# A change to a kernel

A Trainium2 kernel in Tile. Each change is traced through the code before it is run; then its result is given, and at the end why.

## The inputs

From the reference program:

~~~python
D_MODEL = 1024
BATCH = 1
SEQ = 1024
DEPTH = 1
DEC_BATCH = 8
DEC_SEQ = 1
PAST_LEN = 8192
PAGE_SIZE = 128
MIX_WIDTH = 2 * D_MODEL
CONV_CH = MIX_WIDTH // 2
CONV_GROUPS = 16
SHORT_CONV_W = 3
SSM_CH = MIX_WIDTH - CONV_CH
SSM_HEAD_DIM = 64
SSM_HEADS = SSM_CH // SSM_HEAD_DIM
SSM_GROUPS = 2
SSM_STATE = 128
SSM_CONV_W = 4
SSM_CHUNK = 128
XBC_CH = SSM_CH + 2 * SSM_GROUPS * SSM_STATE
IN_COLS = 3 * CONV_CH + SSM_CH + XBC_CH + SSM_HEADS
D_FF = 4 * D_MODEL
ALPHA = (2 * DEPTH) ** 0.25
BETA = (8 * DEPTH) ** -0.25
LN_EPS = 1e-5
RMS_EPS = 1e-5
kernel_name = 'hymba_style_shortconv_mamba2_deepnorm_adaln_step'
_first_inputs = setup_inputs
_narrow_inputs = setup_inputs
~~~

The reference program's inputs, by name, type and shape:

~~~text
x_prompt: float32 [1, 1024, 1024]
x_sample: float32 [8, 1, 1024]
state_conv: float32 [1, 8, 2, 1024]
state_ssm_conv: float32 [1, 8, 3, 1536]
state_ssm: float32 [1, 8, 16, 64, 128]
c_prompt: float32 [1, 1024]
c_sample: float32 [8, 1024]
w_ada: float32 [1, 1024, 6144]
b_ada: float32 [1, 6144]
w_in: float32 [1, 1024, 5648]
conv_w: float32 [1, 3, 1024]
conv_norm_w: float32 [1, 1024]
ssm_conv_w: float32 [1, 4, 1536]
ssm_conv_b: float32 [1, 1536]
dt_bias: float32 [1, 16]
a_log: float32 [1, 16]
d_skip: float32 [1, 16]
ssm_norm_w: float32 [1, 1024]
w_out: float32 [1, 2048, 1024]
ln1_g: float32 [1, 1024]
ln1_b: float32 [1, 1024]
w_up: float32 [1, 1024, 4096]
w_down: float32 [1, 4096, 1024]
ln2_g: float32 [1, 1024]
ln2_b: float32 [1, 1024]
~~~

## The kernel

This version passes the check below. Parts that the changes do not touch are left out, as marked.

~~~python
from contextlib import ExitStack
import numpy as np
import concourse.bacc as bacc
import concourse.bass as bass
import concourse.tile as tile
from concourse import mybir
from concourse.bass_utils import run_bass_kernel_spmd
F32 = mybir.dt.float32
F32R = mybir.dt.float32r
AF = mybir.ActivationFunctionType
ALU = mybir.AluOpType
PSUM = bass.MemoryType.PSUM
DRAM = bass.MemoryType.DRAM
P = 128
D = 1024
TP = 1024
NS = 8
T = TP + NS
NB = 3
BW = T // NB
KD = D // P
HEADS = 16
HD = 64
NST = 128
DFF = 4096
EPS = 1e-5
ALPHA = 2.0 ** 0.25
V_CONVW = 0
V_CNORM = V_CONVW + 24
V_SCW = V_CNORM + 8
V_SCB = V_SCW + 48
V_DSK = V_SCB + 12
V_SNORM = V_DSK + 8
V_G1 = V_SNORM + 8
V_B1 = V_G1 + 8
V_G2 = V_B1 + 8
V_B2 = V_G2 + 8
V_BADA = V_B2 + 8
NV = V_BADA + 48
M_SH1, M_SC1, M_G1, M_SH2, M_SC2, M_G2 = (8 * i for i in range(6))
MMB = 4
SLOTS = {"raw": 2, "whi": 2, "wlo": 2, "G": 2, "xg": 2, "yc": 2}
NFB = 2
NFA = (DFF // P - 6 * NFB) // 4
def blk(ap, lo, hi):
    return ap[:, lo * BW:hi * BW].rearrange("p (b n) -> p b n", n=BW)
def build(tc, ctx, a):
    nc = tc.nc
    dma = nc.sync.dma_start
    act = nc.scalar.activation
    ts = nc.vector.tensor_scalar
    tt = nc.vector.tensor_tensor
    stt = nc.vector.scalar_tensor_tensor
    mm = nc.tensor.matmul
    cp = ctx.enter_context(tc.tile_pool(name="cp", bufs=1))
    sp = ctx.enter_context(tc.tile_pool(name="sp", bufs=1))
    pm = ctx.enter_context(tc.tile_pool(name="pm", bufs=MMB, space=PSUM))
    pq = ctx.enter_context(tc.tile_pool(name="pq", bufs=7 - MMB, space=PSUM))
    dp = ctx.enter_context(tc.tile_pool(name="dp", bufs=1, space=DRAM))
    uid = [0]
    def nm(s):
        uid[0] += 1
        return f"{s}_{uid[0]}"
    def slab(tag, dt=F32):
        return sp.tile([P, T], dt, tag=tag, name=nm(tag), bufs=SLOTS.get(tag, 1))
    def tmp(w=T):
        return sp.tile([P, w], F32, tag="t", name=nm("t"), bufs=4)
    def psm():
        return pm.tile([P, 512], F32, tag="mm", name=nm("mm"))
    def psa():
        return pq.tile([P, 512], F32, tag="ada", name=nm("ada"), bufs=1)
    def pss():
        return pq.tile([P, 512], F32, tag="sm", name=nm("sm"))
    def const(name, shape):
        t = cp.tile(list(shape), F32, tag=name, name=name)
        dma(t, a[name])
        return t
    cs = const("cs", (P, KD, 32))
    vec = const("vec", (P, NV))
    sel = const("sel", (P, 18))
    bada = vec[:, V_BADA:V_BADA + 48]
    for t0 in (M_SC1, M_G1, M_SC2, M_G2):
        nc.vector.tensor_scalar_add(bada[:, t0:t0 + 8], bada[:, t0:t0 + 8], 1.0)
    eps = cp.tile([P, 1], F32, tag="eps", name="eps")
    nc.vector.memset(eps, EPS)
    def after(ins, first):
        tc.add_manual_dep(ins.ins, first.ins.name, mybir.DependencyInfo(
            mybir.DependencyClass.NoSync, mybir.DependencyReason.DATA), reason="table")
    def log_exp_tables():
        return tc.keep_in_program_order(nc.scalar.preload_act_table_set("natural_log_exp_and_others"))
    def rsqrt(y, v, w, tables=None):
        ins = act(y, v, AF.Ln)
        if tables is not None:
            after(ins, tables)
        act(y, y, AF.Exp, scale=-0.5)
        act(w, y, AF.Square)
        stt(w, w, -0.5, v, op0=ALU.mult, op1=ALU.mult)
        stt(y, w, 1.5, y, op0=ALU.add, op1=ALU.mult)
    def vc(base, j):
        return vec[:, base + j:base + j + 1]
    def wsplit(src, w=1024, tags=None):
        def part(tag, dt):
            if tags is None:
                return sp.tile([P, w], dt, tag=tag, name=nm(tag), bufs=2)
            tag = tags["raw whi wlo".split().index(tag)]
            return sp.tile([P, w], dt, tag=tag, name=nm(tag), bufs=SLOTS.get(tag, 1))
        raw = part("raw", F32)
        dma(raw, src)
        hi = part("whi", F32R)
        nc.scalar.copy(hi, raw)
        lo = part("wlo", F32R)
        tt(lo, raw, hi, op=ALU.subtract)
# ... lines 113 to 133 left out
    def prefetch():
        if order:
            name, *ix = order.pop(0)
            tags = ix.pop() if isinstance(ix[-1], tuple) else None
            src = a[name]
            for i in ix:
                src = src[i]
            ahead.append(((name, *ix), wsplit(src, 768 if name == "wdb" else 1024, tags)))
    def weights(*key):
        if not ahead:
            prefetch()
        got, w = ahead.pop(0)
        assert got == key, (got, key)
        prefetch()
        return w
    def split(src, thi, tlo):
        nc.scalar.copy(thi, src)
        tt(tlo, src, thi, op=ALU.subtract)
    def cols(ap, b):
        return ap[:, b * BW:(b + 1) * BW]
    def term(ps, w, x, i, n, b):
        ko, xh, xl = x
        w_h, w_l = (t[:, ko * P:(ko + 1) * P] for t in w)
        for q, (wt, xt) in enumerate(((w_h, xh), (w_h, xl), (w_l, xh))):
            mm(ps[:, :BW], wt, cols(xt, b), start=(i == 0 and q == 0), stop=(i == n - 1 and q == 2))
    def product(w, ks, evac, blocks=range(NB)):
        for b in blocks:
            ps = psm()
            for i, x in enumerate(ks):
                term(ps, w, x, i, len(ks), b)
            evac(b, ps[:, :BW])
            if not quiet[0]:
                next(background, None)
    mod = cp.tile([P, 48, 9], F32, tag="mod", name="mod")
    def ada_part(ps, kp, w):
        for g in range(4):
            k2, half_ = g % 2, g // 2
            c = k2 * 512 + half_ * 256
            mm(ps[32 * g:32 * g + 32, :256], cs[:, 2 * kp + k2, :], w[:, c:c + 256],
               start=(kp == 0), stop=(kp == KD // 2 - 1), tile_position=(0, 32 * g))
    def ada_out(ps, rows):
        sb = sp.tile([P, 256], F32, tag="asb", name=nm("asb"))
        nc.scalar.copy(sb, ps[:, :256])
        pt = pss()
        for q in range(4):
            c = (q % 2) * P
            mm(pt[:, q * 9:(q + 1) * 9], sb[:, c:c + P], sel[:, 9 * (q // 2):9 * (q // 2) + 9], start=True, stop=True)
        pt3 = pt[:, :36].rearrange("p (q c) -> p q c", c=9)
        for q0, q1, r in rows:
            tt(mod[:, r:r + q1 - q0, :], pt3[:, q0:q1, :],
               bada[:, r:r + q1 - q0].unsqueeze(2).to_broadcast([P, q1 - q0, 9]), op=ALU.add)
    def ada_load(n, kp, tag="aw"):
        w = slab(tag)[:, :1024]
        dma(w, a["wada"][n, kp])
        return w
    def ada_later():
        w = ada_load(4, 0)
        for i in range(32):
            yield
            yield
            yield
            n, kp = 4 + i // 4, i % 4
            if kp == 0:
                ps = psa()
            ada_part(ps, kp, w)
            if i < 31:
                w = ada_load(4 + (i + 1) // 4, (i + 1) % 4)
            if kp == 3:
                yield
                ada_out(ps, ((0, 4, (M_G1, M_SH2, M_SC2, M_G2)[(n - 4) // 2] + 4 * (n % 2)),))
    background = ada_later()
    quiet = [True]
    uh = [slab(f"U{2 * j}", F32R) for j in range(KD)]
    ul = [slab(f"U{2 * j + 1}", F32R) for j in range(KD)]
    stage = [f"C{i}" for i in range(4)] + ["yc", "yc", "yt", "st", "G", "G", "xg", "xg", "U14", "U15", "aw", "C0"]
    xin = []
    for q in range(4):
        ps = psa()
        for kp in range(4):
            ada_part(ps, kp, ada_load(q, kp, stage[4 * q + kp]))
        for j in (2 * q, 2 * q + 1):
            x = slab(f"S{j}")
            dma(x, a["xT"][j])
            xin.append(x)
        if q < 2:
            prefetch()
        ada_out(ps, ((0, 2, M_SH1 + 2 * q), (2, 4, M_SC1 + 2 * q)))
        for j in (2 * q, 2 * q + 1):
            x, s, b = xin[j], mod[:, M_SC1 + j], mod[:, M_SH1 + j]
            tt(x[:, TP:], x[:, TP:], s[:, 1:9], op=ALU.mult)
            ts(x[:, :TP], x[:, :TP], s[:, 0:1], b[:, 0:1], op0=ALU.mult, op1=ALU.add)
            tt(x[:, TP:], x[:, TP:], b[:, 1:9], op=ALU.add)
            split(x, uh[j], ul[j])
    wdt = sp.tile([P, KD * 16], F32, tag="cbm", name="wdt")
    dma(wdt, a["wdt"])
    tri = const("tri", (P, P))
    low = const("low", (P, P))
    ident = const("ident", (P, P))
    ones = const("ones", (P, P))
    half = const("half", (P, P))
    id16 = const("id16", (32, 16))
    dtv = const("dtv", (P, 34))
    sct = const("sct", (P, 8 * NS * 2))
    sst = const("sst", (P, 12 * NS * 3))
    ku = [(k, uh[k], ul[k]) for k in range(KD)]
    todo = []
    def project(m, evac):
        product(weights("win", m), ku, evac)
        if todo:
            todo.pop(0)()
    ncp = cp.tile([P, 8, 2], F32, tag="ncp", name="ncp")
    nsp = cp.tile([P, 12, 3], F32, tag="nsp", name="nsp")
    def padded(taps):
        w = taps - 1 + T + NS * taps
        t = tmp(w)
        nc.vector.memset(t[:, 0:taps - 1], 0.0)
        body = t[:, taps - 1:taps - 1 + T]
        tail = t[:, taps - 1 + T:w].rearrange("p (b k) -> p b k", k=taps)
        return t, w, body, tail
    def convolve(t, w, taps, tail, state, wt, out_p, out_s):
        nc.vector.tensor_copy(tail[:, :, 0:taps - 1], state)
        nc.vector.tensor_copy(tail[:, :, taps - 1], t[:, taps - 1 + TP:taps - 1 + T])
        n = w - taps + 1
        r = tmp(n)
        act(r, t[:, 0:n], AF.Copy, scale=wt(0))
        for k in range(1, taps):
            stt(r, t[:, k:k + n], wt(k), r, op0=ALU.mult, op1=ALU.add)
        nc.gpsimd.tensor_copy(out_p, t[:, TP:TP + taps - 1])
        nc.gpsimd.tensor_copy(out_s, tail[:, :, 1:taps])
        first = taps - 1 + T
        nc.vector.tensor_copy(r[:, TP:T], r[:, first:first + NS * taps].rearrange("p (b k) -> p b k", k=taps)[:, :, 0]
                              if first + NS * taps <= n else
                              r[:, first:first + (NS - 1) * taps + 1:taps])
        return r
    sst4 = sst.rearrange("p (i b k) -> p i b k", i=12, k=3)
    sct4 = sct.rearrange("p (i b k) -> p i b k", i=8, k=2)
    def xbc(i, dst):
        t, w, body, tail = padded(4)
        project(32 + i, lambda b, ps: nc.scalar.copy(cols(body, b), ps))
        xbc_conv(i, dst, t, w, tail)
    def xbc_conv(i, dst, t, w, tail):
        r = convolve(t, w, 4, tail, sst4[:, i], lambda k: vc(V_SCW + 12 * k, i), nsp[:, i], sst4[:, i])
        act(dst, r[:, :T], AF.Silu, bias=vc(V_SCB, i))
    bc = [slab(f"C{i}") for i in range(4)]
    xs = [slab(f"S{j}") for j in range(8)]
    pair0 = [(padded(4), weights("win", 40 + i)) for i in range(2)]
    banks = [(i, b, psm() if i == 0 or b == 0 else pss()) for i, b in ((0, 0), (0, 1), (0, 2), (1, 0), (1, 1), (1, 2))]
    for k in range(KD):
        for i, b, ps in banks:
            term(ps, pair0[i][1], ku[k], k, KD, b)
    for i, b, ps in banks:
        nc.scalar.copy(cols(pair0[i][0][2], b), ps[:, :BW])
    quiet[0] = False
    for i in range(2):
        t, w, body, tail = pair0[i][0]
        xbc_conv(8 + i, bc[i], t, w, tail)
    for i in range(2, 4):
        xbc(8 + i, bc[i])
    wdt3 = wdt.rearrange("p (k h) -> p k h", h=16)
    wds = sp.tile([P, KD, 32], F32R, tag="asb", name="wds")
    nc.scalar.copy(wds[:, :, 0:16], wdt3)
    tt(wds[:, :, 16:32], wdt3, wds[:, :, 0:16], op=ALU.subtract)
    dts = tmp()
    for b in range(NB):
        pd = psm()
        for k in range(KD):
            for q, x in enumerate((uh[k], ul[k])):
                mm(pd[:32, :BW], wds[:, k, :], cols(x, b), start=(k == 0 and q == 0), stop=(k == KD - 1 and q == 1))
        nc.scalar.copy(cols(dts[:32], b), pd[:32, :BW])
    NC = TP // P
    DW = NC * HEADS + NS
    def dt_rows(dst, src, bias):
        tt(dst, src[0], bias, op=ALU.add)
        tt(dst, dst, src[1], op=ALU.add)
    def small(tag, w=DW, dt=F32, p=P):
        return cp.tile([p, w], dt, tag=tag, name=tag)
    dt0 = small("dt0")
    nc.vector.memset(dt0, 0.0)
    dta = small("dta")
    dds = cp.tile([16, 2 * NS], F32, tag="dds", name="dds")
    acs = small("acs", 128)
    acd = dp.tile([P, P], F32, tag="acd", name="acd")
    e1d = dp.tile([2, NC * 8, P], F32, tag="e1d", name="e1d")
    e2, e3 = small("e2", 128), small("e3", 128)
    ddx = cp.tile([P, 8, 16], F32, tag="ddx", name="ddx")
    bcd = dp.tile([NS, 512], F32, tag="bcd", name="bcd")
    def dt_start():
        pt = pss()
        for c in range(NC):
            nc.tensor.transpose(pt[:, c * 32:(c + 1) * 32], dts[:32, c * P:(c + 1) * P], ident[:32, :32])
        p4 = pt[:, :256].rearrange("p (c q h) -> p c q h", q=2, h=16)
        dt_rows(dt0[:, :128].rearrange("p (c h) -> p c h", h=16), (p4[:, :, 0], p4[:, :, 1]),
                dtv[:, 0:16].unsqueeze(1).to_broadcast([P, NC, 16]))
        mm(pt[:16, 256:264], id16, dts[:32, TP:T], start=True, stop=True)
        tt(dt0[:16, 128:136], pt[:16, 256:264], dtv[:16, 32:33].to_broadcast([16, NS]), op=ALU.add)
        softplus()
        act(dtv, dtv, AF.Exp)
        stt(dta[:, :128].rearrange("p (c h) -> p c h", h=16), dt0[:, :128].rearrange("p (c h) -> p c h", h=16), -1.0,
            dtv[:, 16:32].unsqueeze(1).to_broadcast([P, NC, 16]), op0=ALU.mult, op1=ALU.mult)
        nc.vector.tensor_copy(dds[:, 0:NS], dt0[:16, 128:136])
        stt(dds[:, NS:], dt0[:16, 128:136], -1.0, dtv[:16, 33:34].to_broadcast([16, NS]), op0=ALU.mult, op1=ALU.mult)
        act(dds[:, NS:], dds[:, NS:], AF.Exp)
# ... lines 336 to 339 left out
        for dst, w in ((e2, low), (e3, ones)):
# ... lines 341 to 345 left out
        rows = tmp(2 * P)
# ... lines 347 to 353 left out
        pt = pss()
# ... lines 355 to 360 left out
        sel = tmp()
# ... lines 362 to 369 left out
        act(dt1, dt1, AF.Exp, scale=-1.0)
        ts(dt2, dt1, 2.0, None, op0=ALU.add)
        nc.vector.reciprocal(dt2, dt2)
        tt(dt1, dt1, dt2, op=ALU.mult)
        tt(dt2, dt1, dt1, op=ALU.mult)
# ... lines 375 to 379 left out
        tt(dt3, dt3, dt1, op=ALU.mult)
        ts(dt0, dt0, 0.0, None, op0=ALU.max)
        stt(dt0, dt3, 2.0, dt0, op0=ALU.mult, op1=ALU.add)
    wide = {}
    def sample_step(j):
        g = j // 4
        if j % 4 == 0:
            for i, nme in ((g, "b"), (2 + g, "c")):
                wide[nme] = sp.tile([P, NS, P], F32, tag="G", name=nm("G"), bufs=2)
                dma(wide[nme], bcd[:, i * P:(i + 1) * P].partition_broadcast(P))
        s0, w0 = (sp.tile([P, NS, NST], F32, tag="xg", name=nm("xg"), bufs=2) for _ in range(2))
        dma(s0, a["ssm"][j])
        xdt = sp.tile([P, NS], F32, tag="xdt", name=nm("xdt"))
# ... lines 393 to 397 left out
        ptt(s0, s0, w0, op=ALU.add)
# ... lines 399 to 401 left out
    def sample_end(j, x, w0):
        ys = sp.tile([P, NS], F32, tag="ys", name=nm("ys"))
        nc.vector.tensor_reduce(ys, w0, axis=mybir.AxisListType.X, op=ALU.add)
        stt(x, x, vc(V_DSK, j), ys, op0=ALU.mult, op1=ALU.add)
    dt_start()
    pending = []
    def sample(j):
        if j < 8:
            got = sample_step(j)
        if pending:
            sample_end(*pending.pop())
        if j < 8:
            pending.append((j, *got))
# ... lines 415 to 417 left out
    st = sp.tile([P, D], F32, tag="st", name="st")
    def heads(ap, c, g):
        return ap[:, c * 16 + 8 * g:c * 16 + 8 * g + 8].unsqueeze(2).to_broadcast([P, 8, HD])
    def hview(ap):
        return ap.rearrange("p (h d) -> p h d", d=HD)
    def ssd_pre(c):
        sl = slice(c * P, (c + 1) * P)
        xg = [sp.tile([P, 2, 512], F32, tag="xg", name=nm("xg"), bufs=2) for _ in range(2)]
# ... lines 426 to 428 left out
        cbm = sp.tile([P, 2, P], F32, tag="cbm", name=nm("cbm"))
# ... lines 430 to 433 left out
        bt = sp.tile([P, 2 * P], F32, tag="bt", name=nm("bt"))
        nc.scalar.copy(bt, pb[:, :2 * P])
        Gs = []
        for g in range(2):
            G = sp.tile([P, 8, P], F32, tag="G", name=nm("G"), bufs=2)
# ... lines 439 to 450 left out
        yt = sp.tile([P, 8, P], F32, tag="yt", name=nm("yt"))
# ... lines 452 to 485 left out
    def ssd_end(c, yt):
        sl = slice(c * P, (c + 1) * P)
        for j in range(8):
            x = xs[j][:, sl]
            stt(x, x, vc(V_DSK, j), yt[:, j], op0=ALU.mult, op1=ALU.add)
    ycd = [dp.tile([P, T], F32, tag=f"ycd{j}", name=f"ycd{j}") for j in range(8)]
    def stat(dst, w, src, n, b0=0, b1=NB):
        for b in range(b0, b1):
            c = slice(b * BW, (b + 1) * BW)
            pn = pss()
            mm(pn[:, :BW], w, src[:, c], start=True, stop=True)
            act(dst[:, c], pn[:, :BW], AF.Identity, bias=eps, scale=1.0 / n)
    def gated(j):
        gc = tmp()
        project(8 + j, lambda b, ps: nc.scalar.copy(cols(gc, b), ps))
        t, w, body, tail = padded(3)
        project(16 + j, lambda b, ps: tt(cols(body, b), ps, cols(gc, b), op=ALU.mult))
        r = convolve(t, w, 3, tail, sct4[:, j], lambda k: vc(V_CONVW + 8 * k, j), ncp[:, j], sct4[:, j])
        y = slab("yc")
        project(j, lambda b, ps: tt(cols(y, b), ps, cols(r, b), op=ALU.mult))
        return y
    def gated_norm(j, y):
        sq = tmp()
        act(sq, y, AF.Square)
        stat(sq, half, sq, HD)
        rs = tmp()
        rsqrt(rs, sq, tmp(), tables)
        stt(y, y, vc(V_CNORM, j), rs, op0=ALU.mult, op1=ALU.mult)
        dma(ycd[j], y)
    tables = log_exp_tables()
    y = gated(0)
# ... lines 517 to 532 left out
    def pair(tags):
        return [slab(t, F32R) for t in tags]
    kc = []
    def conv_operand(k):
        y = tmp()
        dma(y, ycd[k])
        h, l = pair(early[k] if k < 4 else (f"U{2 * k}", f"U{2 * k + 1}"))
        split(y, h, l)
        kc.append((k, h, l))
    for g in range(2):
        for j in range(4 * g, 4 * g + 4):
            sz = tmp()
            project(24 + j, lambda b, ps: act(cols(sz, b), ps, AF.Silu))
            if 2 <= j < 6:
                conv_operand(j - 2)
            tt(xs[j], xs[j], sz, op=ALU.mult)
            if j % 4 == 0:
                acc = slab("yc")
                act(acc, xs[j], AF.Square)
            else:
                act(sz, xs[j], AF.Square)
                nc.gpsimd.tensor_tensor(acc, acc, sz, op=ALU.add)
        if g:
            for k in range(4, 8):
                conv_operand(k)
        stat(acc, ones, acc, 512)
        rs = tmp()
        rsqrt(rs, acc, tmp(), log_exp_tables())
        for j in range(4 * g, 4 * g + 4):
            stt(xs[j], xs[j], vc(V_SNORM, j), rs, op0=ALU.mult, op1=ALU.mult)
    for _ in background:
        pass
    quiet[0] = True
    x1 = [slab(f"U{m}") for m in range(8)]
    def gate_add(dst, ps, row, m, b):
        lo, hi = b * BW, min((b + 1) * BW, TP)
        stt(dst[:, lo:hi], ps[:, :hi - lo], mod[:, row + m, 0:1], dst[:, lo:hi], op0=ALU.mult, op1=ALU.add)
        if b == NB - 1:
            gs = sp.tile([P, NS], F32, tag="gs", name=nm("gs"))
            tt(gs, ps[:, hi - lo:], mod[:, row + m, 1:9], op=ALU.mult)
            tt(dst[:, TP:T], dst[:, TP:T], gs, op=ALU.add)
    for m in range(8):
        dma(x1[m], a["xT"][m])
        act(x1[m], x1[m], AF.Copy, scale=ALPHA)
        product(weights("wout", 0, m), kc, lambda b, ps: gate_add(x1[m], ps, M_G1, m, b))
    ks = []
    for k in range(8):
        h, l = pair(("yc", "yc") if k == 0 else early[k - 1] if k < 5 else (f"U{2 * k - 2}", f"U{2 * k - 1}"))
        split(xs[k], h, l)
        ks.append((k, h, l))
    class Norm:
        def __init__(self, x, tags):
            self.x = x
            self.base, self.s, self.q = [slab(t) for t in tags]
        def add(self, m, b0, b1):
            c = slice(b0 * BW, b1 * BW)
            x = self.x[m]
            if m == 0:
                self.total(self.base, (x,), P, b0, b1)
            tt(x[:, c], x[:, c], self.base[:, c], op=ALU.subtract)
            if m == 0:
                act(self.q[:, c], x[:, c], AF.Square)
                return
            w = tmp()
            act(w[:, c], x[:, c], AF.Square)
            if m == 7:
                self.last = w
                return
            nc.gpsimd.tensor_tensor(self.q[:, c], self.q[:, c], w[:, c], op=ALU.add)
            tt(self.s[:, c], (self.s if m > 1 else self.x[0])[:, c], x[:, c], op=ALU.add)
        def total(self, dst, srcs, n, b0, b1, bias=None):
            for b in range(b0, b1):
                c = slice(b * BW, (b + 1) * BW)
                pn = pss()
                for i, src in enumerate(srcs):
                    mm(pn[:, :BW], ones, src[:, c], start=(i == 0), stop=(i == len(srcs) - 1))
                if bias is None:
                    act(dst[:, c], pn[:, :BW], AF.Copy, scale=1.0 / n)
                else:
                    act(dst[:, c], pn[:, :BW], AF.Identity, scale=1.0 / n, bias=bias)
        def finish(self, b0, b1):
            c = slice(b0 * BW, b1 * BW)
            self.total(self.base, (self.s, self.x[7]), D, b0, b1)
            self.total(self.q, (self.q, self.last), D, b0, b1, eps)
            w = self.s
            act(w[:, c], self.base[:, c], AF.Square)
            tt(w[:, c], self.q[:, c], w[:, c], op=ALU.subtract)
            rsqrt(self.q[:, c], w[:, c], tmp()[:, c])
        def apply(self, m, b0, b1):
            c = slice(b0 * BW, b1 * BW)
            x = self.x[m]
            tt(x[:, c], x[:, c], self.base[:, c], op=ALU.subtract)
            tt(x[:, c], x[:, c], self.q[:, c], op=ALU.mult)
    va = mod[:, M_SC2:M_SC2 + 8, :]
    vb = mod[:, M_SH2:M_SH2 + 8, :]
    vw = tmp(72).rearrange("p (k c) -> p k c", c=9)
    g1b = vec[:, V_G1:V_G1 + 8].unsqueeze(2).to_broadcast([P, 8, 9])
    b1b = vec[:, V_B1:V_B1 + 8].unsqueeze(2).to_broadcast([P, 8, 9])
    tt(vw, va, b1b, op=ALU.mult)
    tt(vb, vb, vw, op=ALU.add)
    tt(va, va, g1b, op=ALU.mult)
    agb = cp.tile([P, 16], F32, tag="agb", name="agb")
    ts(agb, vec[:, V_G1:V_G1 + 16], ALPHA, None, op0=ALU.mult)
    ln1 = Norm(x1, ("st", "U14", "U15"))
    vh = [h for _, h, _ in ks]
    vl = [l for _, _, l in ks]
    def normed(k, b):
        c = slice(b * BW, (b + 1) * BW)
        cpr = slice(b * BW, min((b + 1) * BW, TP))
        ln1.apply(k, b, b + 1)
        v = tmp()
        act(v[:, cpr], x1[k][:, cpr], AF.Identity, scale=va[:, k, 0:1], bias=vb[:, k, 0:1])
        if b == NB - 1:
            tt(v[:, TP:], x1[k][:, TP:], va[:, k, 1:9], op=ALU.mult)
            tt(v[:, TP:], v[:, TP:], vb[:, k, 1:9], op=ALU.add)
        split(v[:, c], vh[k][:, c], vl[k][:, c])
    def rescale(k, b):
        c = slice(b * BW, (b + 1) * BW)
        act(x1[k][:, c], x1[k][:, c], AF.Identity, scale=agb[:, k:k + 1], bias=agb[:, 8 + k:9 + k])
    wo = {}
    for b in range(NB):
        for m in range(8):
            if b == 0 or m % 2:
                wo[m] = weights("wout", 1, m)
            product(wo[m], ks, lambda b, ps: gate_add(x1[m], ps, M_G1, m, b), (b,))
            ln1.add(m, b, b + 1)
            if b:
                normed(m, b - 1)
                rescale(m, b - 1)
        ln1.finish(b, b + 1)
    for k in range(8):
        normed(k, NB - 1)
    for k in range(8):
        rescale(k, NB - 1)
    kv = [(k, vh[k], vl[k]) for k in range(8)]
    ht = [("S0", "S1"), ("S2", "S3"), ("S4", "S5"), ("S6", "S7"), ("U14", "U15"), ("yt", "st")]
    hn = 0
    def hidden_start(i):
        nonlocal hn
        h, l = pair(ht[hn % len(ht)])
        hn += 1
        r = tmp()
        def evac(b, ps):
            x = cols(r, b)
            act(x, ps, AF.Relu)
            tt(x, x, x, op=ALU.mult)
            split(x, cols(h, b), cols(l, b))
        return weights("wup", i), evac, (h, l)
    def hidden(i):
        w, evac, hl = hidden_start(i)
        product(w, kv, evac)
        return hl
    for f in range(NFA):
        kh = []
        if f == 0:
            two = [hidden_start(i) for i in range(2)]
            for b in range(NB):
                for w, evac, _ in two:
                    product(w, kv, evac, (b,))
            kh = [t[2] for t in two]
        kh += [hidden(4 * f + i) for i in range(len(kh), 4)]
        for mp in range(4):
            w = weights("wda", f, mp)
# ... lines 696 to 698 left out
    for f in range(NFB):
        kh = [hidden(4 * NFA + 6 * f + i) for i in range(6)]
        kf = [(i, h, l) for i, (h, l) in enumerate(kh)]
        if f < NFB - 1:
            for m in range(8):
                product(weights("wdb", f, m), kf, lambda b, ps: gate_add(x1[m], ps, M_G2, m, b))
            continue
        ln2 = Norm(x1, ("xg", "xg", "yc"))
        def output(m, b):
            c = slice(b * BW, (b + 1) * BW)
            ln2.apply(m, b, b + 1)
            if b == NB - 1 and m % 2:
                ts(x1[m][:, c], x1[m][:, c], vc(V_G2, m), vc(V_B2, m), op0=ALU.mult, op1=ALU.add)
            else:
                act(x1[m][:, c], x1[m][:, c], AF.Identity, scale=vc(V_G2, m), bias=vc(V_B2, m))
            dma(a["o_y"][m, :, c], x1[m][:, c])
        wd = []
        for b in range(NB):
            for m in range(8):
                if b == 0:
                    wd.append(weights("wdb", f, m))
                product(wd[m], kf, lambda b, ps: gate_add(x1[m], ps, M_G2, m, b), (b,))
                ln2.add(m, b, b + 1)
                if b:
                    output(m, b - 1)
            ln2.finish(b, b + 1)
        for m in range(8):
            output(m, NB - 1)
_OUT = {
    "o_y": (8, P, T),
    "o_ncp": (P, 8, 2),
    "o_ncs": (P, 8, NS, 2),
# ... lines 731 to 735 left out
def kernel(**inputs):
    g = {k: np.asarray(v) for k, v in inputs.items()}
    c_ = np.ascontiguousarray
    f32 = np.float32
    def cols(v):
        return v.reshape(-1, P).T
    a = {}
    a["xT"] = c_(np.concatenate([g["x_prompt"][0], g["x_sample"][:, 0]], 0).T).reshape(KD, P, T)
    cc = np.concatenate([g["c_prompt"], g["c_sample"]], 0)
    a["cs"] = np.zeros((P, KD, 32), f32)
    a["cs"][:, :, :9] = cc.reshape(9, KD, P).transpose(2, 1, 0)
    r = np.arange(P)[:, None]
    a["sel"] = ((r % 32 == np.arange(18) % 9) & (r // 64 == np.arange(18) // 9)).astype(f32)
    wa = g["w_ada"][0]
    order = []
    for q in range(4):
        order.append(np.concatenate([wa[:, 256 * q:256 * q + 256], wa[:, D + 256 * q:D + 256 * q + 256]], 1))
    for n in range(4, 12):
        order.append(wa[:, 512 * n:512 * n + 512])
# ... lines 755 to 769 left out
    row = np.concatenate([g["dt_bias"][0], g["a_log"][0]])
    both = np.stack([g["dt_bias"][0], g["a_log"][0]], 1)
    a["dtv"] = c_(np.concatenate([np.broadcast_to(row, (P, 32)), np.tile(both, (8, 1))], 1))
# ... lines 773 to 781 left out
    a["id16"] = np.tile(np.eye(16, dtype=f32), (2, 1))
    nc = bacc.Bacc("TRN2", target_bir_lowering=False, num_devices=1)
    aps = {n: nc.dram_tensor("in_" + n, v.shape, F32, kind="ExternalInput").ap() for n, v in a.items()}
    for n, s in _OUT.items():
        aps[n] = nc.dram_tensor(n, s, F32, kind="ExternalOutput").ap()
# ... lines 787 to 802 left out
~~~

## The check

Each version is built for the chip and then run in the instruction-level simulator with its race detector on. The run must end, and the outputs must be finite and agree with the reference within bounds. A version can fail by a data race, a semaphore race, a deadlock, NaN or inf, wrong values, a read of memory that it has not written, or a refusal by the build. The simulator fills memory that was never written with NaN and refuses most reads of bytes that still belong to an earlier tile. Tile gives a tile its slot at its first write; tiles of one tag take their slots in the order in which the code first writes them, while other ready work may be reordered; a deadlock over slots is found when the kernel is built. The race detector takes semaphore waits and drains, with what follows from them, as order. Queue order serves between TensorE's matmuls and transposes, except in the row-tile case below; on another engine it does not order a compute instruction's write after an earlier compute instruction's read, whatever the distance. It also counts as data races, when nothing orders them, two engines on one PSUM bank and 32-partition quadrant, reads included; two matmuls from different row tiles of one tiling mode into one bank and quadrant; and two Pool instructions in which different Q7 cores both read or both write the same 16 partitions, the cores being counted from each operand's start partition. A wait on an engine's compute instruction covers its earlier compute instructions. Most reads of SBUF or PSUM bytes last written under another tensor's name are refused, padding included.

## Change 1, to the kernel above

~~~diff
--- before.py
+++ after.py
@@ -42,8 +42,11 @@
 SLOTS = {"raw": 2, "whi": 2, "wlo": 2, "G": 2, "xg": 2, "yc": 2}
 NFB = 2
 NFA = (DFF // P - 6 * NFB) // 4
-def blk(ap, lo, hi):
-    return ap[:, lo * BW:hi * BW].rearrange("p (b n) -> p b n", n=BW)
+BLOCKS = [(b * BW, (b + 1) * BW) for b in range(NB)]
+LATER = [BLOCKS[2], BLOCKS[0], BLOCKS[1]]
+LAST = LATER[:2] + [(BW, 2 * BW - 128), (2 * BW - 128, 2 * BW)]
+def cols(ap, b):
+    return ap[:, b[0]:b[1]]
 def build(tc, ctx, a):
     nc = tc.nc
     dma = nc.sync.dma_start
@@ -63,8 +66,8 @@
         return f"{s}_{uid[0]}"
     def slab(tag, dt=F32):
         return sp.tile([P, T], dt, tag=tag, name=nm(tag), bufs=SLOTS.get(tag, 1))
-    def tmp(w=T):
-        return sp.tile([P, w], F32, tag="t", name=nm("t"), bufs=4)
+    def tmp(w=T, dt=F32):
+        return sp.tile([P, w], dt, tag="t", name=nm("t"), bufs=5)
     def psm():
         return pm.tile([P, 512], F32, tag="mm", name=nm("mm"))
     def psa():
@@ -77,7 +80,7 @@
         return t
     cs = const("cs", (P, KD, 32))
     vec = const("vec", (P, NV))
-    sel = const("sel", (P, 18))
+    ident = const("ident", (P, P))
     bada = vec[:, V_BADA:V_BADA + 48]
     for t0 in (M_SC1, M_G1, M_SC2, M_G2):
         nc.vector.tensor_scalar_add(bada[:, t0:t0 + 8], bada[:, t0:t0 + 8], 1.0)
@@ -149,19 +152,17 @@
     def split(src, thi, tlo):
         nc.scalar.copy(thi, src)
         tt(tlo, src, thi, op=ALU.subtract)
-    def cols(ap, b):
-        return ap[:, b * BW:(b + 1) * BW]
     def term(ps, w, x, i, n, b):
         ko, xh, xl = x
         w_h, w_l = (t[:, ko * P:(ko + 1) * P] for t in w)
         for q, (wt, xt) in enumerate(((w_h, xh), (w_h, xl), (w_l, xh))):
-            mm(ps[:, :BW], wt, cols(xt, b), start=(i == 0 and q == 0), stop=(i == n - 1 and q == 2))
-    def product(w, ks, evac, blocks=range(NB)):
+            mm(ps[:, :b[1] - b[0]], wt, cols(xt, b), start=(i == 0 and q == 0), stop=(i == n - 1 and q == 2))
+    def product(w, ks, evac, blocks=BLOCKS):
         for b in blocks:
             ps = psm()
             for i, x in enumerate(ks):
                 term(ps, w, x, i, len(ks), b)
-            evac(b, ps[:, :BW])
+            evac(b, ps[:, :b[1] - b[0]])
             if not quiet[0]:
                 next(background, None)
     mod = cp.tile([P, 48, 9], F32, tag="mod", name="mod")
@@ -171,19 +172,19 @@
             c = k2 * 512 + half_ * 256
             mm(ps[32 * g:32 * g + 32, :256], cs[:, 2 * kp + k2, :], w[:, c:c + 256],
                start=(kp == 0), stop=(kp == KD // 2 - 1), tile_position=(0, 32 * g))
-    def ada_out(ps, rows):
+    def ada_out(ps, rows, pt):
         sb = sp.tile([P, 256], F32, tag="asb", name=nm("asb"))
         nc.scalar.copy(sb, ps[:, :256])
-        pt = pss()
         for q in range(4):
-            c = (q % 2) * P
-            mm(pt[:, q * 9:(q + 1) * 9], sb[:, c:c + P], sel[:, 9 * (q // 2):9 * (q // 2) + 9], start=True, stop=True)
-        pt3 = pt[:, :36].rearrange("p (q c) -> p q c", c=9)
+            nc.tensor.transpose(pt[:, q * P:(q + 1) * P], sb[:, (q % 2) * P:(q % 2 + 1) * P], ident)
+        pt4 = pt.rearrange("p (q g c) -> p q g c", q=4, g=4)
         for q0, q1, r in rows:
-            tt(mod[:, r:r + q1 - q0, :], pt3[:, q0:q1, :],
-               bada[:, r:r + q1 - q0].unsqueeze(2).to_broadcast([P, q1 - q0, 9]), op=ALU.add)
+            g = q0 // 2 * 2
+            m = mod[:, r:r + q1 - q0, :]
+            tt(m, pt4[:, q0:q1, g, :9], bada[:, r:r + q1 - q0].unsqueeze(2).to_broadcast([P, q1 - q0, 9]), op=ALU.add)
+            tt(m, m, pt4[:, q0:q1, g + 1, :9], op=ALU.add)
     def ada_load(n, kp, tag="aw"):
-        w = slab(tag)[:, :1024]
+        w = slab(tag)[:, :1024] if tag != "aw" else sp.tile([P, 1024], F32, tag=tag, name=nm(tag))
         dma(w, a["wada"][n, kp])
         return w
     def ada_later():
@@ -200,13 +201,24 @@
                 w = ada_load(4 + (i + 1) // 4, (i + 1) % 4)
             if kp == 3:
                 yield
-                ada_out(ps, ((0, 4, (M_G1, M_SH2, M_SC2, M_G2)[(n - 4) // 2] + 4 * (n % 2)),))
+                r = (M_G1, M_SH2, M_SC2, M_G2)[(n - 4) // 2] + 4 * (n % 2)
+                ada_out(ps, ((0, 2, r), (2, 4, r + 2)), pss())
     background = ada_later()
     quiet = [True]
+    def padded(taps):
+        w = taps - 1 + T + NS * taps
+        t = tmp(w)
+        nc.vector.memset(t[:, 0:taps - 1], 0.0)
+        body = t[:, taps - 1:taps - 1 + T]
+        tail = t[:, taps - 1 + T:w].rearrange("p (b k) -> p b k", k=taps)
+        return t, w, body, tail
     uh = [slab(f"U{2 * j}", F32R) for j in range(KD)]
     ul = [slab(f"U{2 * j + 1}", F32R) for j in range(KD)]
     stage = [f"C{i}" for i in range(4)] + ["yc", "yc", "yt", "st", "G", "G", "xg", "xg", "U14", "U15", "aw", "C0"]
     xin = []
+    pair0 = [padded(4) for i in range(2)]
+    banks = [(i, b, psm() if i == 0 or not b[0] else pss()) for i in range(2) for b in BLOCKS]
+    pt = pss()
     for q in range(4):
         ps = psa()
         for kp in range(4):
@@ -217,7 +229,7 @@
             xin.append(x)
         if q < 2:
             prefetch()
-        ada_out(ps, ((0, 2, M_SH1 + 2 * q), (2, 4, M_SC1 + 2 * q)))
+        ada_out(ps, ((0, 2, M_SH1 + 2 * q), (2, 4, M_SC1 + 2 * q)), pt)
         for j in (2 * q, 2 * q + 1):
             x, s, b = xin[j], mod[:, M_SC1 + j], mod[:, M_SH1 + j]
             tt(x[:, TP:], x[:, TP:], s[:, 1:9], op=ALU.mult)
@@ -228,9 +240,11 @@
     dma(wdt, a["wdt"])
     tri = const("tri", (P, P))
     low = const("low", (P, P))
-    ident = const("ident", (P, P))
     ones = const("ones", (P, P))
-    half = const("half", (P, P))
+    half32 = tmp(P)
+    dma(half32, a["half"])
+    half = cp.tile([P, P], F32R, tag="half", name="half")
+    nc.scalar.copy(half, half32)
     id16 = const("id16", (32, 16))
     dtv = const("dtv", (P, 34))
     sct = const("sct", (P, 8 * NS * 2))
@@ -243,13 +257,6 @@
             todo.pop(0)()
     ncp = cp.tile([P, 8, 2], F32, tag="ncp", name="ncp")
     nsp = cp.tile([P, 12, 3], F32, tag="nsp", name="nsp")
-    def padded(taps):
-        w = taps - 1 + T + NS * taps
-        t = tmp(w)
-        nc.vector.memset(t[:, 0:taps - 1], 0.0)
-        body = t[:, taps - 1:taps - 1 + T]
-        tail = t[:, taps - 1 + T:w].rearrange("p (b k) -> p b k", k=taps)
-        return t, w, body, tail
     def convolve(t, w, taps, tail, state, wt, out_p, out_s):
         nc.vector.tensor_copy(tail[:, :, 0:taps - 1], state)
         nc.vector.tensor_copy(tail[:, :, taps - 1], t[:, taps - 1 + TP:taps - 1 + T])
@@ -276,16 +283,15 @@
         act(dst, r[:, :T], AF.Silu, bias=vc(V_SCB, i))
     bc = [slab(f"C{i}") for i in range(4)]
     xs = [slab(f"S{j}") for j in range(8)]
-    pair0 = [(padded(4), weights("win", 40 + i)) for i in range(2)]
-    banks = [(i, b, psm() if i == 0 or b == 0 else pss()) for i, b in ((0, 0), (0, 1), (0, 2), (1, 0), (1, 1), (1, 2))]
+    w0 = [weights("win", 40 + i) for i in range(2)]
     for k in range(KD):
         for i, b, ps in banks:
-            term(ps, pair0[i][1], ku[k], k, KD, b)
+            term(ps, w0[i], ku[k], k, KD, b)
     for i, b, ps in banks:
-        nc.scalar.copy(cols(pair0[i][0][2], b), ps[:, :BW])
+        nc.scalar.copy(cols(pair0[i][2], b), ps[:, :BW])
     quiet[0] = False
     for i in range(2):
-        t, w, body, tail = pair0[i][0]
+        t, w, body, tail = pair0[i]
         xbc_conv(8 + i, bc[i], t, w, tail)
     for i in range(2, 4):
         xbc(8 + i, bc[i])
@@ -294,7 +300,7 @@
     nc.scalar.copy(wds[:, :, 0:16], wdt3)
     tt(wds[:, :, 16:32], wdt3, wds[:, :, 0:16], op=ALU.subtract)
     dts = tmp()
-    for b in range(NB):
+    for b in BLOCKS:
         pd = psm()
         for k in range(KD):
             for q, x in enumerate((uh[k], ul[k])):
@@ -307,9 +313,9 @@
         tt(dst, dst, src[1], op=ALU.add)
     def small(tag, w=DW, dt=F32, p=P):
         return cp.tile([p, w], dt, tag=tag, name=tag)
+    dta = None
     dt0 = small("dt0")
     nc.vector.memset(dt0, 0.0)
-    dta = small("dta")
     dds = cp.tile([16, 2 * NS], F32, tag="dds", name="dds")
     acs = small("acs", 128)
     acd = dp.tile([P, P], F32, tag="acd", name="acd")
@@ -318,6 +324,8 @@
     ddx = cp.tile([P, 8, 16], F32, tag="ddx", name="ddx")
     bcd = dp.tile([NS, 512], F32, tag="bcd", name="bcd")
     def dt_start():
+        nonlocal dta
+        dta = tmp(DW)
         pt = pss()
         for c in range(NC):
             nc.tensor.transpose(pt[:, c * 32:(c + 1) * 32], dts[:32, c * P:(c + 1) * P], ident[:32, :32])
@@ -489,12 +497,12 @@
             x = xs[j][:, sl]
             stt(x, x, vc(V_DSK, j), yt[:, j], op0=ALU.mult, op1=ALU.add)
     ycd = [dp.tile([P, T], F32, tag=f"ycd{j}", name=f"ycd{j}") for j in range(8)]
-    def stat(dst, w, src, n, b0=0, b1=NB):
-        for b in range(b0, b1):
-            c = slice(b * BW, (b + 1) * BW)
+    def stat(dst, w, srcs, n):
+        for b in BLOCKS:
             pn = pss()
-            mm(pn[:, :BW], w, src[:, c], start=True, stop=True)
-            act(dst[:, c], pn[:, :BW], AF.Identity, bias=eps, scale=1.0 / n)
+            for i, src in enumerate(srcs):
+                mm(pn[:, :BW], w, cols(src, b), start=(i == 0), stop=(i == len(srcs) - 1))
+            act(cols(dst, b), pn[:, :BW], AF.Identity, bias=eps, scale=1.0 / n)
     def gated(j):
         gc = tmp()
         project(8 + j, lambda b, ps: nc.scalar.copy(cols(gc, b), ps))
@@ -507,7 +515,9 @@
     def gated_norm(j, y):
         sq = tmp()
         act(sq, y, AF.Square)
-        stat(sq, half, sq, HD)
+        parts = tmp(dt=F32R), tmp(dt=F32R)
+        split(sq, *parts)
+        stat(sq, half, parts, HD)
         rs = tmp()
         rsqrt(rs, sq, tmp(), tables)
         stt(y, y, vc(V_CNORM, j), rs, op0=ALU.mult, op1=ALU.mult)
@@ -539,6 +549,7 @@
         h, l = pair(early[k] if k < 4 else (f"U{2 * k}", f"U{2 * k + 1}"))
         split(y, h, l)
         kc.append((k, h, l))
+    sums = []
     for g in range(2):
         for j in range(4 * g, 4 * g + 4):
             sz = tmp()
@@ -552,22 +563,24 @@
             else:
                 act(sz, xs[j], AF.Square)
                 nc.gpsimd.tensor_tensor(acc, acc, sz, op=ALU.add)
-        if g:
-            for k in range(4, 8):
-                conv_operand(k)
-        stat(acc, ones, acc, 512)
-        rs = tmp()
-        rsqrt(rs, acc, tmp(), log_exp_tables())
-        for j in range(4 * g, 4 * g + 4):
-            stt(xs[j], xs[j], vc(V_SNORM, j), rs, op0=ALU.mult, op1=ALU.mult)
+        sums.append(acc)
+    for k in range(4, 8):
+        conv_operand(k)
     for _ in background:
         pass
     quiet[0] = True
     x1 = [slab(f"U{m}") for m in range(8)]
+    def group_norm(g):
+        acc = sums[g]
+        stat(acc, ones, (acc,), 512)
+        rs = tmp()
+        rsqrt(rs, acc, tmp(), tables)
+        for j in range(4 * g, 4 * g + 4):
+            stt(xs[j], xs[j], vc(V_SNORM, j), rs, op0=ALU.mult, op1=ALU.mult)
     def gate_add(dst, ps, row, m, b):
-        lo, hi = b * BW, min((b + 1) * BW, TP)
+        lo, hi = b[0], min(b[1], TP)
         stt(dst[:, lo:hi], ps[:, :hi - lo], mod[:, row + m, 0:1], dst[:, lo:hi], op0=ALU.mult, op1=ALU.add)
-        if b == NB - 1:
+        if b[1] > TP:
             gs = sp.tile([P, NS], F32, tag="gs", name=nm("gs"))
             tt(gs, ps[:, hi - lo:], mod[:, row + m, 1:9], op=ALU.mult)
             tt(dst[:, TP:T], dst[:, TP:T], gs, op=ALU.add)
@@ -575,6 +588,10 @@
         dma(x1[m], a["xT"][m])
         act(x1[m], x1[m], AF.Copy, scale=ALPHA)
         product(weights("wout", 0, m), kc, lambda b, ps: gate_add(x1[m], ps, M_G1, m, b))
+        if m == 0:
+            tables = log_exp_tables()
+            group_norm(0)
+            group_norm(1)
     ks = []
     for k in range(8):
         h, l = pair(("yc", "yc") if k == 0 else early[k - 1] if k < 5 else (f"U{2 * k - 2}", f"U{2 * k - 1}"))
@@ -584,45 +601,52 @@
         def __init__(self, x, tags):
             self.x = x
             self.base, self.s, self.q = [slab(t) for t in tags]
-        def add(self, m, b0, b1):
-            c = slice(b0 * BW, b1 * BW)
-            x = self.x[m]
+        def add(self, m, b, last):
+            x, q, s = cols(self.x[m], b), cols(self.q, b), cols(self.s, b)
             if m == 0:
-                self.total(self.base, (x,), P, b0, b1)
-            tt(x[:, c], x[:, c], self.base[:, c], op=ALU.subtract)
+                self.total(self.base, (x,), P, b)
+            self.shift(m, b)
             if m == 0:
-                act(self.q[:, c], x[:, c], AF.Square)
+                act(q, x, AF.Square)
                 return
-            w = tmp()
-            act(w[:, c], x[:, c], AF.Square)
-            if m == 7:
-                self.last = w
+            w = cols(tmp(), b)
+            act(w, x, AF.Square)
+            if m == 7 and last:
+                self.rest = (x,), (w,)
                 return
-            nc.gpsimd.tensor_tensor(self.q[:, c], self.q[:, c], w[:, c], op=ALU.add)
-            tt(self.s[:, c], (self.s if m > 1 else self.x[0])[:, c], x[:, c], op=ALU.add)
-        def total(self, dst, srcs, n, b0, b1, bias=None):
-            for b in range(b0, b1):
-                c = slice(b * BW, (b + 1) * BW)
-                pn = pss()
-                for i, src in enumerate(srcs):
-                    mm(pn[:, :BW], ones, src[:, c], start=(i == 0), stop=(i == len(srcs) - 1))
-                if bias is None:
-                    act(dst[:, c], pn[:, :BW], AF.Copy, scale=1.0 / n)
-                else:
-                    act(dst[:, c], pn[:, :BW], AF.Identity, scale=1.0 / n, bias=bias)
-        def finish(self, b0, b1):
-            c = slice(b0 * BW, b1 * BW)
-            self.total(self.base, (self.s, self.x[7]), D, b0, b1)
-            self.total(self.q, (self.q, self.last), D, b0, b1, eps)
-            w = self.s
-            act(w[:, c], self.base[:, c], AF.Square)
-            tt(w[:, c], self.q[:, c], w[:, c], op=ALU.subtract)
-            rsqrt(self.q[:, c], w[:, c], tmp()[:, c])
-        def apply(self, m, b0, b1):
-            c = slice(b0 * BW, b1 * BW)
-            x = self.x[m]
-            tt(x[:, c], x[:, c], self.base[:, c], op=ALU.subtract)
-            tt(x[:, c], x[:, c], self.q[:, c], op=ALU.mult)
+            nc.gpsimd.tensor_tensor(q, q, w, op=ALU.add)
+            tt(s, s if m > 1 else cols(self.x[0], b), x, op=ALU.add)
+            self.rest = (), ()
+        def total(self, dst, srcs, n, b, bias=None):
+            pn = pss()[:, :b[1] - b[0]]
+            for i, src in enumerate(srcs):
+                mm(pn, ones, src, start=(i == 0), stop=(i == len(srcs) - 1))
+            if bias is None:
+                act(cols(dst, b), pn, AF.Copy, scale=1.0 / n)
+            else:
+                act(cols(dst, b), pn, AF.Identity, scale=1.0 / n, bias=bias)
+        def shift(self, m, b):
+            x = cols(self.x[m], b)
+            tt(x, x, cols(self.base, b), op=ALU.subtract)
+        def scale(self, m, b):
+            x = cols(self.x[m], b)
+            tt(x, x, cols(self.q, b), op=ALU.mult)
+        def finish(self, b, between=((), ())):
+            base, s, q = cols(self.base, b), cols(self.s, b), cols(self.q, b)
+            self.total(self.base, (s, *self.rest[0]), D, b)
+            act(s, base, AF.Square)
+            self.total(self.q, (q, *self.rest[1]), D, b, eps)
+            tt(s, q, s, op=ALU.subtract)
+            w = cols(tmp(), b)
+            act(q, s, AF.Ln)
+            act(q, q, AF.Exp, scale=-0.5)
+            act(w, q, AF.Square)
+            for m in between[0]:
+                self.shift(m, b)
+            stt(w, w, -0.5, s, op0=ALU.mult, op1=ALU.mult)
+            for m in between[1]:
+                self.shift(m, b)
+            stt(q, w, 1.5, q, op0=ALU.add, op1=ALU.mult)
     va = mod[:, M_SC2:M_SC2 + 8, :]
     vb = mod[:, M_SH2:M_SH2 + 8, :]
     vw = tmp(72).rearrange("p (k c) -> p k c", c=9)
@@ -636,34 +660,48 @@
     ln1 = Norm(x1, ("st", "U14", "U15"))
     vh = [h for _, h, _ in ks]
     vl = [l for _, _, l in ks]
+    def modulate(k, b):
+        v = tmp()
+        lo, hi = b[0], min(b[1], TP)
+        act(v[:, lo:hi], x1[k][:, lo:hi], AF.Identity, scale=va[:, k, 0:1], bias=vb[:, k, 0:1])
+        if b[1] > TP:
+            tt(v[:, TP:T], x1[k][:, TP:T], va[:, k, 1:9], op=ALU.mult)
+            tt(v[:, TP:T], v[:, TP:T], vb[:, k, 1:9], op=ALU.add)
+        return cols(v, b)
     def normed(k, b):
-        c = slice(b * BW, (b + 1) * BW)
-        cpr = slice(b * BW, min((b + 1) * BW, TP))
-        ln1.apply(k, b, b + 1)
-        v = tmp()
-        act(v[:, cpr], x1[k][:, cpr], AF.Identity, scale=va[:, k, 0:1], bias=vb[:, k, 0:1])
-        if b == NB - 1:
-            tt(v[:, TP:], x1[k][:, TP:], va[:, k, 1:9], op=ALU.mult)
-            tt(v[:, TP:], v[:, TP:], vb[:, k, 1:9], op=ALU.add)
-        split(v[:, c], vh[k][:, c], vl[k][:, c])
+        ln1.shift(k, b)
+        ln1.scale(k, b)
+        split(modulate(k, b), cols(vh[k], b), cols(vl[k], b))
     def rescale(k, b):
-        c = slice(b * BW, (b + 1) * BW)
-        act(x1[k][:, c], x1[k][:, c], AF.Identity, scale=agb[:, k:k + 1], bias=agb[:, 8 + k:9 + k])
+        x = cols(x1[k], b)
+        act(x, x, AF.Identity, scale=agb[:, k:k + 1], bias=agb[:, 8 + k:9 + k])
     wo = {}
-    for b in range(NB):
+    for i, b in enumerate(LATER):
         for m in range(8):
-            if b == 0 or m % 2:
+            if i == 0 or m % 2:
                 wo[m] = weights("wout", 1, m)
             product(wo[m], ks, lambda b, ps: gate_add(x1[m], ps, M_G1, m, b), (b,))
-            ln1.add(m, b, b + 1)
-            if b:
-                normed(m, b - 1)
-                rescale(m, b - 1)
-        ln1.finish(b, b + 1)
+            ln1.add(m, b, i == NB - 1)
+            if i:
+                normed(m, LATER[i - 1])
+                rescale(m, LATER[i - 1])
+        if i < NB - 1:
+            ln1.finish(b)
+    with tc.manual_schedule(engines={mybir.EngineType.DVE, mybir.EngineType.Activation}):
+        ln1.finish(b, (range(4), (4, 5)))
+        v = {}
+        for k in range(10):
+            if k + 6 < 8:
+                ln1.shift(k + 6, b)
+            if k < 8:
+                ln1.scale(k, b)
+                v[k] = modulate(k, b)
+            if 1 <= k <= 8:
+                nc.scalar.copy(cols(vh[k - 1], b), v[k - 1])
+            if k >= 2:
+                tt(cols(vl[k - 2], b), v[k - 2], cols(vh[k - 2], b), op=ALU.subtract)
     for k in range(8):
-        normed(k, NB - 1)
-    for k in range(8):
-        rescale(k, NB - 1)
+        rescale(k, b)
     kv = [(k, vh[k], vl[k]) for k in range(8)]
     ht = [("S0", "S1"), ("S2", "S3"), ("S4", "S5"), ("S6", "S7"), ("U14", "U15"), ("yt", "st")]
     hn = 0
@@ -686,7 +724,7 @@
         kh = []
         if f == 0:
             two = [hidden_start(i) for i in range(2)]
-            for b in range(NB):
+            for b in LATER:
                 for w, evac, _ in two:
                     product(w, kv, evac, (b,))
             kh = [t[2] for t in two]
@@ -705,25 +743,35 @@
             continue
         ln2 = Norm(x1, ("xg", "xg", "yc"))
         def output(m, b):
-            c = slice(b * BW, (b + 1) * BW)
-            ln2.apply(m, b, b + 1)
-            if b == NB - 1 and m % 2:
-                ts(x1[m][:, c], x1[m][:, c], vc(V_G2, m), vc(V_B2, m), op0=ALU.mult, op1=ALU.add)
-            else:
-                act(x1[m][:, c], x1[m][:, c], AF.Identity, scale=vc(V_G2, m), bias=vc(V_B2, m))
-            dma(a["o_y"][m, :, c], x1[m][:, c])
+            x = cols(x1[m], b)
+            ln2.shift(m, b)
+            ln2.scale(m, b)
+            act(x, x, AF.Identity, scale=vc(V_G2, m), bias=vc(V_B2, m))
+            dma(a["o_y"][m, :, b[0]:b[1]], x)
         wd = []
-        for b in range(NB):
+        for i, b in enumerate(LAST):
             for m in range(8):
-                if b == 0:
+                if i == 0:
                     wd.append(weights("wdb", f, m))
                 product(wd[m], kf, lambda b, ps: gate_add(x1[m], ps, M_G2, m, b), (b,))
-                ln2.add(m, b, b + 1)
-                if b:
-                    output(m, b - 1)
-            ln2.finish(b, b + 1)
-        for m in range(8):
-            output(m, NB - 1)
+                ln2.add(m, b, i == len(LAST) - 1)
+                if i:
+                    output(m, LAST[i - 1])
+            if i < len(LAST) - 1:
+                ln2.finish(b)
+        w = b[1] - b[0]
+        y = tmp(8 * w).rearrange("p (m c) -> p m c", m=8)
+        with tc.manual_schedule(engines={mybir.EngineType.DVE, mybir.EngineType.Activation}):
+            ln2.finish(b, (range(4), range(4, 8)))
+            for m in range(8):
+                x = cols(x1[m], b)
+                ln2.scale(m, b)
+                if m % 2:
+                    ts(y[:, m], x, vc(V_G2, m), vc(V_B2, m), op0=ALU.mult, op1=ALU.add)
+                else:
+                    act(y[:, m], x, AF.Identity, scale=vc(V_G2, m), bias=vc(V_B2, m))
+                if m % 4 == 3:
+                    dma(a["o_y"][m - 3:m + 1, :, b[0]:b[1]].rearrange("m p c -> p m c"), y[:, m - 3:m + 1])
 _OUT = {
     "o_y": (8, P, T),
     "o_ncp": (P, 8, 2),
@@ -744,8 +792,6 @@
     cc = np.concatenate([g["c_prompt"], g["c_sample"]], 0)
     a["cs"] = np.zeros((P, KD, 32), f32)
     a["cs"][:, :, :9] = cc.reshape(9, KD, P).transpose(2, 1, 0)
-    r = np.arange(P)[:, None]
-    a["sel"] = ((r % 32 == np.arange(18) % 9) & (r // 64 == np.arange(18) // 9)).astype(f32)
     wa = g["w_ada"][0]
     order = []
     for q in range(4):
~~~

### Trace

1. Hunks in order.
- Module: `blk` removed; `BLOCKS`, `LATER`, `LAST`, `cols` on (lo, hi) pairs. T = 1032, BW = 344.
- `tmp`: tag "t" 4 to 5 slots, dtype argument.
- `sel` replaced by `ident`, loaded early.
- `term`/`product`: width `b[1]-b[0]`.
- `ada_out`: four transposes into a passed `pt`, two adds into `mod`.
- `ada_load`: "aw" tile 1024 wide.
- `ada_later`: two row pairs, `pss()` passed.
- `padded`, `pair0`, `banks` (tags "mm", "sm") and one shared `pt` moved before the q loop.
- `half` becomes F32R through `half32`.
- `dta` moves from `cp` to tag "t".
- `stat` takes several sources; `gated_norm` splits `sq` into two more "t" tiles.
- Group norm deferred to `group_norm` after m == 0.
- `Norm` rewritten; `LATER`/`LAST` loops; two `manual_schedule` blocks; staged `y`; host `sel` removed.

2. Blocks. BLOCKS = (0,344), (344,688), (688,1032). LATER = (688,1032), (0,344), (344,688). LAST = (688,1032), (0,344), (344,560), (560,688). Each set covers 0..1032 once. Only the first has `b[1] > TP`, where `gate_add` uses hi = 1024, `ps[:, 336:]` being 8 columns. Widths fit one bank.

3. `ada_out` values. `ada_part` puts group g = k2 + 2·half on partitions 32g.., 256 columns. The old selector summed rows with `r % 32 == c` and `r // 64 == q // 2`, so groups 0+1 for q = 0,1 and 2+3 for q = 2,3. Now `pt[:, q*128 + r]` holds `sb[r, (q%2)*128 + p]`; `pt4` splits r into g and c = 32. Rows (0,2): g = 0, adds groups 0 and 1. Rows (2,4): g = 2, groups 2 and 3. Same sums. In `ada_later`, (0,2,r) and (2,4,r+2) equal the old (0,4,r). Each `tt` has one PSUM tensor input, and the output `mod` is SBUF. All 128 partitions of `ps[:, :256]` are matmul-written since `cs` has 32 columns, zeros past 9. All 512 columns of `pt` are written, four transposes each overwriting; the Trainium skill, PSUM — Partial Sum Buffer, states that packed 128×128 transposes in one bank are fine because nothing accumulates.

4. PSUM slots. `pq` has 7 − 4 = 3 slots for "sm", one for "ada"; "mm" has 4; 8 banks. Creation order of "sm": banks (1,(344,688)), (1,(688,1032)), then `pt`. First-write order: `pt` at q = 0, then the two banks in the `term` loop. Three live tiles, three slots. `pt` is last read at q = 3. "mm": i = 0 three blocks plus (1,(0,344)) = 4. No cycle. Reuse of `pt` across q is a write after read on one tile, tracked by Tile, as is the bank.

5. Early "t" use. `pair0` memsets write two "t" tiles before the q loop; they stay live until `xbc_conv`. `half32` is a third, released after `nc.scalar.copy(half, half32)`. `convolve` adds `r`. At most 4 of 5.

6. `dta` as `tmp(DW)`. Readers: in `dt_start` the printed write is `stt(dta[:, :128]...)`; the reads sit in lines left out, so its lifetime cannot be read here. The `nonlocal` makes it visible to other closures. If it is read only by the sums inside `dt_start`, it is short-lived; if the SSD chunks read it, it holds one slot through `gated`. Columns 128:136 are not written in the printed lines, and as a fresh `cp` tile they were not memset either, so a read of them would have hit NaN or a refusal before.

7. `gated_norm` slots. `sq`, two parts: 3 live. `stat` writes `sq` blocks from the parts; parts are released after the third block's matmuls. `rs` and the rsqrt scratch bring the count: sq, rs, w = 3, with parts freed independently. Peak need is 3, against 3 before with 4 slots. In `gated`: gc, t, then r after gc's last read; with a long-lived `dta` the total is 4 or 5. The interleaving of `gated` with `gated_norm` is in lines 517–532, left out; as sequential calls each releases its "t" tiles before returning (`y` is "yc"). The matmul `half`(F32R) × parts(F32R) matches the operand types of `term`. `split(sq, ...)` reads `sq` before `act(cols(dst, b))` overwrites it, a tracked write after read.

8. "yc" (2 slots). `sums` keeps both `acc` tiles live until `group_norm`. The next "yc" tiles are `pair(("yc","yc"))` for ks[0], written after both norms read `acc`. `kc` uses `early[k]` for k < 4; `early` is left out, but `ks` takes "yc" twice beside `early[k-1]`, and `kc` was already live beside `acc` before. `group_norm` scales `xs`, first used in `split(xs[k], ...)` afterwards. `tables` is reassigned in `build`'s scope and read by the closure after assignment.

9. `Norm`. `add` at m = 0: `total(base, (x,), P)` then `shift`. m = 1..6 accumulate q and s. m = 7, not last: accumulated, `rest = (), ()`, finish sums s and q alone: all eight terms. m = 7, last: `rest` gives x7 and w, as before. `finish`: `act(s, base, Square)` follows the matmul that read s, then `s = q − s`, then the same Newton step as `rsqrt`. `total` receives already-sliced sources. For ln1's last block, shifts are 0–3, 4–5 in `finish` and 6, 7 at k = 0, 1; x7 is shifted after `total` read it. Scale k = 0..7, hi copies k−1 = 0..7, lo k−2 = 0..7. Complete. ln2 shifts 0–7, scales all, stores m 0–3 and 4–7.

10. vh/vl alias ks. `normed(m, LATER[i-1])` overwrites ks[m] in the previous block's columns, while current products read `cols(xt, b)` only. The order of `weights` keys is unchanged: i == 0 or odd m for "wout", i == 0 for "wdb".

11. Manual block slots, ln1. `rest` w is freed after `total(q)`; finish's w after the last `stt`. v[k] is written at trip k, v[k−2] freed later in that trip: 3 live, 5 slots, and every release precedes the need in program order. ln2: `y` is 8×128 = 1024 wide, under the tag's maximum 1067; rest w, finish w, y = 3. What `manual_schedule` does to waits, the Trainium skill does not say; DVE chains such as `shift` then `scale` on x rely on Tile's dependency tracking.

12. SBUF. Added: one "t" slot, 1067×4 = 4268 B per partition. Removed: `sel` 72 B, `dta` 544 B, "aw" 32 B. Net about 3.6 KiB. `early` and other tags are left out, so the total cannot be formed; an overflow is possible, not shown.

13. Weighing. No printed line gives a certain fault. Possible ones, in order met: SBUF overflow at build (step 12), a "t" slot cycle if `dta` is long-lived (step 6), ordering inside `manual_schedule`. The riskiest new access is the shared `pt` beside the two "sm" banks, closed by `bufs=7 - MMB` giving three slots. The forecast is a pass.

Verdict before the run: it passes the check (chance of passing: 62 in 100).

### Result

The version passed the check.

## Why change 1 passed

A near version failed with a data race:

~~~text
PsumBankConflict: PSUM bank conflict (core 0): PE WRITE(ada_25_108) and the earlier PE WRITE(ada_25_108) both use PSUM bank 7, partitions 0-31, and nothing orders them: the earlier instruction is PE instruction #18 and engine PE is only synchronized with PE instructions through #16. PSUM collision: two Tensor Engine matmuls from different row tiles (stationary operands at SBUF partitions 0 and 64, tiling mode 64x128) write the same PSUM bank quadrant (partitions 0-127 and 0-127) without ordering. The PE array runs different row tiles of one tiling mode concurrently; on trn2 this is NRT error 1004 (PSUM_COLLISION) at 4 or more fp32 columns per matmul and silently wrong sums at 1-2 columns.
[cut]
~~~

From that version to this one (the hunks that bear on the fault; 2 others are left out):

~~~diff
--- before.py
+++ after.py
@@ -173,15 +173,15 @@
             mm(ps[32 * g:32 * g + 32, :256], cs[:, 2 * kp + k2, :], w[:, c:c + 256],
                start=(kp == 0), stop=(kp == KD // 2 - 1), tile_position=(0, 32 * g))
-    def ada_out(ps, rows):
+    def ada_out(ps, rows, pt):
         sb = sp.tile([P, 256], F32, tag="asb", name=nm("asb"))
         nc.scalar.copy(sb, ps[:, :256])
         for q in range(4):
-            h, c = slice(64 * (q // 2), 64 * (q // 2) + 64), slice((q % 2) * P, (q % 2) * P + P)
-            nc.tensor.transpose(ps[:, 256 + 64 * q:320 + 64 * q], sb[h, c], ident[h, h])
-        pt = ps[:, 256:].rearrange("p (q g c) -> p q g c", q=4, g=2)
+            nc.tensor.transpose(pt[:, q * P:(q + 1) * P], sb[:, (q % 2) * P:(q % 2 + 1) * P], ident)
+        pt4 = pt.rearrange("p (q g c) -> p q g c", q=4, g=4)
         for q0, q1, r in rows:
+            g = q0 // 2 * 2
             m = mod[:, r:r + q1 - q0, :]
-            tt(m, pt[:, q0:q1, 0, :9], bada[:, r:r + q1 - q0].unsqueeze(2).to_broadcast([P, q1 - q0, 9]), op=ALU.add)
-            tt(m, m, pt[:, q0:q1, 1, :9], op=ALU.add)
+            tt(m, pt4[:, q0:q1, g, :9], bada[:, r:r + q1 - q0].unsqueeze(2).to_broadcast([P, q1 - q0, 9]), op=ALU.add)
+            tt(m, m, pt4[:, q0:q1, g + 1, :9], op=ALU.add)
     def ada_load(n, kp, tag="aw"):
         w = slab(tag)[:, :1024] if tag != "aw" else sp.tile([P, 1024], F32, tag=tag, name=nm(tag))
@@ -218,4 +219,5 @@
     pair0 = [padded(4) for i in range(2)]
     banks = [(i, b, psm() if i == 0 or not b[0] else pss()) for i in range(2) for b in BLOCKS]
+    pt = pss()
     for q in range(4):
         ps = psa()
~~~

The closest risk is the four transposes in `ada_out`, which all write one PSUM bank. The line `nc.tensor.transpose(pt[:, q * P:(q + 1) * P], sb[:, (q % 2) * P:(q % 2 + 1) * P], ident)` reads all 128 partitions from partition 0, so no second row tile exists and TensorE queue order suffices. The four outputs need 4 × 128 = 512 columns, hence the separate `pt = pss()`.

The near version transposed `sb[h, c]` against `ident[h, h]`, with `h` at 0:64 for q = 0, 1 and 64:128 for q = 2, 3, into `ps[:, 256 + 64 * q:320 + 64 * q]`. That matches the message: tile `ada_25_108`, stationary operands at partitions 0 and 64, mode 64x128, outputs on partitions 0-127. Stationary operands at 0 and 64 make the pair one transpose from each half; the message does not name q.

The rule comes from the message and from the Trainium skill, PSUM — Partial Sum Buffer, which agree: writes from different row tiles of one tiling mode into one bank and quadrant need synchronisation, and disjoint columns do not help. At 64 columns per transpose the message's threshold of 4 is exceeded.

`ada_part` writes the bank of `ps` in both versions (in this one the transposes write `pt` instead), with every stationary slice `cs[:, 2 * kp + k2, :]` starting at partition 0 and the outputs at `32 * g`, as `tile_position=(0, 32 * g)` states: row 0, one quadrant per group. Neither version on a chip: not run.

The trace in hindsight. The forecast was right, but no step tested the deciding property. Step 3 passed the transposes on values and accumulation without noting their single row tile; step 13 named the slot count of `pt` as the main risk. Step 4's count of 3 + 1 + 4 = 8 banks holds.

Step 7 is false at "the total is 4 or 5": `gc`, `t`, `r` and `dta` make at most 4. Its "as sequential calls" was a guess, since `project` runs `todo.pop(0)()` and the callers are left out. Steps 6, 8 and 12 also rested on left-out lines. Step 2's "Only the first has `b[1] > TP`" is true of LATER and LAST but false of BLOCKS, where it is the third. Step 12's net is 4268 − 72 − 544 − 32 = 3620 B, about 3.5 KiB and not 3.6.

The result settles, for build and simulator, the SBUF fit, the "t" slots and ordering inside `manual_schedule`.

To carry over. When a change packs several TensorE transposes or matmuls into one PSUM bank, read the start partition of each one's SBUF operands. Slices starting at 0 and at 64 are different row tiles, which queue order does not separate when they are of one tiling mode and write the same bank and quadrant.
